# A change to a kernel

A Trainium2 kernel in raw Bass. Each change is traced through the code before it is run; then its result is given, and at the end why.

## The inputs

From the reference program:

~~~python
D_MODEL = 1024
BATCH = 1
SEQ = 512
DEPTH = 2
N_MIXERS = 2
QK_DIM = 64
V_DIM = 2 * QK_DIM
N_HEADS = D_MODEL // V_DIM
ROPE_DIM = QK_DIM // 4
ROPE_THETA = 500000.0
Q_BLOCK = 128
POOL_WINDOWS = (2, 4, 8, 16)
N_POOL_GROUPS = len(POOL_WINDOWS)
POOL_GROUP = D_MODEL // N_POOL_GROUPS
D_FF = 4 * D_MODEL
EPS = 1e-6
LAMBDA_STD = 0.1
kernel_name = "hybrid_diffattn_multiscale_pool_encoder"
_drawn_inputs = setup_inputs
def setup_inputs(seed: int = 0) -> dict:
    key = jax.random.key(seed)
    ks = jax.random.split(key, 20)
    n_attn = (DEPTH + N_MIXERS - 1) // N_MIXERS
    n_pool = DEPTH // N_MIXERS
    f32 = jnp.float32
    nrm = lambda k, shape, s: jax.random.normal(k, shape, f32) * s
    x = jax.random.normal(ks[0], (BATCH, SEQ, D_MODEL), f32)
    offsets = jax.random.randint(ks[1], (BATCH, 1), 0, 4096, dtype=jnp.int32)
    positions = (offsets + jnp.arange(SEQ, dtype=jnp.int32)[None, :]).astype(jnp.int32)
    return {
        "x": x,
        "positions": positions,
        "norm_mix": 1.0 + nrm(ks[2], (DEPTH, D_MODEL), 0.05),
        "norm_mlp": 1.0 + nrm(ks[3], (DEPTH, D_MODEL), 0.05),
        "attn_w_qkv": nrm(ks[4], (n_attn, D_MODEL, 3 * D_MODEL), D_MODEL ** -0.5),
        "attn_w_o": nrm(ks[5], (n_attn, N_HEADS * V_DIM, D_MODEL), (N_HEADS * V_DIM) ** -0.5),
        "attn_q_gain": 1.0 + nrm(ks[6], (n_attn, QK_DIM), 0.05),
        "attn_k_gain": 1.0 + nrm(ks[7], (n_attn, QK_DIM), 0.05),
        "attn_lam_q1": nrm(ks[8], (n_attn, QK_DIM), LAMBDA_STD),
        "attn_lam_k1": nrm(ks[9], (n_attn, QK_DIM), LAMBDA_STD),
        "attn_lam_q2": nrm(ks[10], (n_attn, QK_DIM), LAMBDA_STD),
        "attn_lam_k2": nrm(ks[11], (n_attn, QK_DIM), LAMBDA_STD),
        "attn_sub_gain": 1.0 + nrm(ks[12], (n_attn, V_DIM), 0.05),
        "pool_w": nrm(ks[13], (n_pool, N_POOL_GROUPS, POOL_GROUP, POOL_GROUP), POOL_GROUP ** -0.5),
        "pool_scale": 0.5 + nrm(ks[14], (n_pool, D_MODEL), 0.05),
        "mlp_w1": nrm(ks[15], (DEPTH, D_MODEL, D_FF), D_MODEL ** -0.5),
        "mlp_w2": nrm(ks[16], (DEPTH, D_FF, D_MODEL), D_FF ** -0.5),
    }
def setup_inputs(seed=0):
    import zlib
    import numpy as np
    out = dict(_drawn_inputs(seed))
    spreads = {}
    factors = {'attn_lam_k1': 8.0, 'attn_lam_q2': 8.0}
    for name, (base, spread) in spreads.items():
        noise = np.random.default_rng([zlib.crc32(name.encode()), seed]).standard_normal(out[name].shape)
        drawn = base * np.exp(spread * noise) if base else spread * noise
        out[name] = __import__('jax').numpy.asarray(drawn.astype(out[name].dtype))
    for name, factor in factors.items():
        out[name] = (out[name] * factor).astype(out[name].dtype)
    return out
~~~

## The kernel

This version passes the check below. Parts that the changes do not touch are left out, as marked.

~~~python
import math
from contextlib import ExitStack
import numpy as np
import concourse.bass as bass
from concourse import mybir
F32 = mybir.dt.float32
F32R = mybir.dt.float32r
I32 = mybir.dt.int32
ALU = mybir.AluOpType
ACT = mybir.ActivationFunctionType
AX = mybir.AxisListType
P = 128
D = 1024
S = 512
DFF = 4096
QK = 64
VD = 128
NH = D // VD
# ... lines 19 to 27 left out
BANK = 512
SLAB = 8 * BANK
PIECE = SLAB // 4
FB = 512
NB = DFF // FB
CH = FB // P
# ... lines 34 to 52 left out
def filler_steps():
    at = {(u // 2, u % 2): u * 11 // 16 for u in range(2 * F_V)}
    at |= {(F_V + u // 2, u % 2): 11 + u * 7 // 8 for u in range(2 * (F_Y - F_V))}
    for f in range(F_Y, F_END):
        at |= {(f, u): step for u, (step, _) in enumerate(W_O_PARTS[f - F_Y])}
# ... lines 58 to 76 left out
SIDE_NO = {(what, n): k for k, (_, what, n) in enumerate(SIDE)}
# ... lines 78 to 87 left out
NP = len(PRODUCTS)
P1, P7, P6, P5, P2, P3, P4 = range(NP)
PRODUCT_BANK = (4, 6, 0, 2, 4, 6, 2)
BANK_FREED = {P2: P1, P3: P7, P4: P5}
# ... lines 92 to 96 left out
PLAIN_HOME = {B11: 0, B12: 1, B21: 2, B22: 3}
PIECES = (B11, B12, B21, B22)
PIECE_FREED = {B11: P1, B12: P7, B21: P2, B22: P3}
# ... lines 100 to 102 left out
UNITS = ((0, 0), (1, 0), (2, 0), (3, 0), (2, 1), (3, 1), (0, 1), (1, 1))
NU = len(UNITS)
SUM_HOME = {(0, 0): P2, (1, 0): P4, (1, 1): P1, (0, 1): P3}
# ... lines 106 to 114 left out
def y_at(b):
    return before_block(b, 2 * NP, NU)
def w2_at(b):
    return before_block(b, NP, len(PLAIN_ORDER))
def u_at(b):
    return before_block(b, len(U_ORDER), CH)
# ... lines 121 to 124 left out
def build_trunk(nc, x, positions, norm_mix, norm_mlp, w_qkv, w_o, q_gain, k_gain, lam_q1, lam_k1,
                lam_q2, lam_k2, sub_gain, pool_w, pool_scale, w1, w2, out):
    ctx = ExitStack()
    with ctx:
# ... lines 129 to 167 left out
        u_raw, u_hi, s_raw, s_hi, a11_lo = inside(
            qk_region, ("u_raw", [P, CH, S], F32), ("u_hi", [P, CH, S], F32R), ("s_raw", [P, 4, 2, HALF_T], F32),
            ("s_hi", [P, 3, 2, HALF_T], F32R), ("a11_lo", [P, 2, HALF_T], F32R))
        u_lo, _, s_lo = inside(qk_region, ("u_lo", [P, CH, S], F32R), ("u_hi_again", [P, CH, S], F32R),
# ... lines 172 to 175 left out
        (val0,) = inside(v_region, ("val0", [P, 2, NT, BANK], F32R))
        (x_nat,) = inside(v_region, ("x_nat", [P, NT, D], F32))
        acc = inside(v_region, *[(f"acc{i}", [P, 2, BANK], F32) for i in range(NP)])
        late = v_region + NP * 4 * 1024
        t_shape = [P, 2, BANK]
# ... lines 181 to 189 left out
        b_hi = inside(w_at[1], *[(f"b_hi{k}", t_shape, F32R) for k in range(4)])
        w2_raw = dict(zip(PIECES, lb)) | {T3: lb[1], T1: lt1, T2: lt2, T4: lt4}
        w2_lo = dict(zip(PIECES, lb_lo)) | {T3: lb_lo[1], T1: lt1_lo, T2: lt2_lo, T4: lt4_lo}
        early, later = slice(0, HALF_T), slice(HALF_T, S)
        u_part = {A11: u_raw[:, 0:2, early], "A21": u_raw[:, 0:2, later], A12: u_raw[:, 2:4, early],
                  A22: u_raw[:, 2:4, later]} | {n: s_raw[:, k, :, :] for k, n in enumerate(S_ORDER)}
        u_part_hi = {A11: u_hi[:, 0:2, early], S3: u_hi[:, 0:2, later], A12: u_hi[:, 2:4, early],
                     A22: u_hi[:, 2:4, later], S1: s_hi[:, 0, :, :], S2: s_hi[:, 1, :, :], S4: s_hi[:, 2, :, :]}
        u_part_lo = {A11: a11_lo[:], A12: u_lo[:, 2:4, early], A22: u_lo[:, 2:4, later]}
        u_part_lo |= {n: s_lo[:, k, :, :] for k, n in enumerate(S_ORDER)}
# ... lines 200 to 214 left out
        (val1,) = inside(x_region, ("val1", [P, 2, NT, BANK], F32R))
# ... lines 216 to 248 left out
        pair = [ctx.enter_context(nc.psum_tensor(f"pair{k}", [P, 2, BANK], F32)) for k in range(2)]
        bank = [pair[k // 2][:, k % 2, :] for k in range(4)]
        bank += [ctx.enter_context(nc.psum_tensor(f"bank{k}", [P, BANK], F32)) for k in range(4, 8)]
# ... lines 252 to 263 left out
        stored = [sem(f"stored{k}") for k in range(4)]
# ... lines 265 to 309 left out
        y_ready = sem("y_ready")
        y_added = sem("y_added")
# ... lines 312 to 322 left out
        xo_added = sem("xo_added")
# ... lines 324 to 355 left out
        def sum_part(unit):
            t, nh = unit
            return acc[SUM_HOME[t // 2, nh]][:, t % 2, :]
# ... lines 359 to 362 left out
        def reach(t):
            b0, b1 = max(t * P - PAD, 0), min(t * P + P + PAD, S)
            c0 = b0 - (t * P - PAD)
            return b0, b1, slice(c0, c0 + b1 - b0)
        def turn_dst(what, n):
# ... lines 368 to 371 left out
            return qkT_hi[n % 2][:, "qk".index(what), :], qkT_lo[n % 2][:, "qk".index(what), :]
# ... lines 373 to 380 left out
        def piece(slab, k):
            if slab < WO0:
                n0 = PROJ[slab][0] * D + PROJ[slab][1] * BANK
                return w_qkv.rearrange("(c p) n -> p c n", p=P)[:, 2 * k:2 * k + 2, n0:n0 + BANK]
# ... lines 385 to 391 left out
        def w2_piece(b, n):
            layer, j = divmod(b, NB)
            f0 = j * FB + (int(n[1]) - 1) * 2 * P
            n0 = (int(n[2]) - 1) * BANK
            return w2[layer][f0:f0 + 2 * P, n0:n0 + BANK].rearrange("(k p) n -> p k n", p=P)
        block = ctx.enter_context(nc.Block())
        @block.sync
        def _(sp):
            xv = x.rearrange("a (t p) d -> p (a t) d", p=P)
            for t in range(NT):
                sp.dma_start(x_nat[:, t, :], xv[:, t, :]).then_inc(x_loaded[t], 16)
                sp.dma_start(raw[t][:].rearrange("p (a b) -> p a b", a=2), piece(0, t)).then_inc(raw_loaded[t], 16)
            def load(slab, k, src, width=PIECE):
                sp.wait_ge(w_lo_done, slab * 4 + (k - 3))
                dst = raw[k][:, 0:width]
                if len(src.shape) == 3:
                    dst = dst.rearrange("p (a b) -> p a b", a=src.shape[1])
                sp.dma_start(dst, src).then_inc(raw_loaded[k], 16)
            for s in range(1, MLP0):
                for k in range(4):
                    load(s, k, piece(s, k))
            def load_w1(b, ks):
                for k in ks:
                    load(w1_slab(b), k, w1_piece(b, k))
            def load_pool(ks):
                for k in ks:
                    load(POOLS, k, piece(POOLS, k), 2 * GW)
            def load_w2(b):
                for n in (B11, B12, B22, B21) if b == 0 else PIECES:
                    if b == 0:
                        sp.wait_ge(wo_ready, 2 * NC)
                    elif first(b):
                        sp.wait_ge(y_ready, y_at(b))
                    else:
                        sp.wait_ge(y_ready, y_at(b - 1) + 2 * PIECE_FREED[n] + 2)
                    sp.dma_start(w2_raw[n][:], w2_piece(b, n)).then_inc(w2_loaded[n], 16)
            load_w1(0, range(4))
            load_w1(1, range(4))
            load_w2(0)
            for b in range(2 * NB - 1):
                if b == NB - 2:
                    load_pool((0, 1))
                    load_w2(b + 1)
                    load_pool((2, 3))
                    load_w1(NB, (0, 1))
                    load_w1(NB, (2, 3))
                    load_w1(NB + 1, (0, 1))
                    load_w2(NB)
# ... lines 440 to 455 stand in the diff
            links = [0]
            def link(ins):
                links[0] += 1
                ins.then_inc(pool_chain, 1)
                pool.wait_ge(pool_chain, links[0])
            g.memset(minus_half[:], -0.5).then_inc(consts, 1)
            g.memset(ones[:], 1.0).then_inc(consts, 1)
            link(g.memset(ident[:], 0.0))
            g.affine_select(out=ident[:], in_=ident[:], compare_op=ALU.not_equal, fill=1.0, base=0,
                            pattern=[[-1, P]], channel_multiplier=1).then_inc(consts, 1)
            pool.wait_ge(pos_loaded, 16)
            g.tensor_copy(pos_rows[0:NT, :], posi[0:NT, :]).then_inc(pos_rows_ready, 1)
            pool.wait_ge(consts, 1)
            for i in range(HALF):
                freq = g.memset(inv_freq[:, i:i + 1], float(np.float32(THETA ** (-2.0 * i / ROPE))))
            link(freq)
            T = [ropet[:, n, :] for n in range(16)]
            ang, whole, rem, low, turns_, part, cnt = T[4], T[5], T[6], T[7], T[8], T[9], T[10]
            MAGIC = 1.5 * 2.0 ** 23
            TWO_PI = 2.0 * math.pi
            LIMIT = 3.1415925
            def round_to(dst, src, scale=1.0):
                link(g.tensor_scalar(dst, src, scale, MAGIC, ALU.mult, ALU.add))
                link(g.tensor_scalar(dst, dst, -MAGIC, None, ALU.add))
            def split12(c):
                m, e = math.frexp(c)
                a = math.ldexp(round(m * 2 ** 12), e - 12)
                return a, float(np.float32(c - a))
            def axpy(dst, c, a, b, scaled=T[12]):
                link(g.tensor_scalar(scaled, a, c, None, ALU.mult))
                link(g.tensor_tensor(dst, scaled, b, ALU.add))
            def angle_digits():
# ... lines 488 to 495 left out
            def fraction(dst, count, unit):
                frac = unit / TWO_PI
# ... lines 498 to 502 left out
            def angle_turns():
                link(g.tensor_tensor(turns_, turns_, T[11], ALU.add))
# ... lines 505 to 510 left out
            def angle_reduced():
# ... lines 512 to 515 left out
                for n, shift in enumerate((0.0, math.pi / 2)):
                    link(g.tensor_scalar(T[n], low, shift, None, ALU.add))
# ... lines 518 to 520 left out
            def rope_tables():
                pool.wait_ge(rope_act, 1)
                pool.wait_ge(rope_loaded, 16 * 2)
                for n in range(2):
                    for table, src in ((rope_s[n], T[2]), (rope_c[n], T[3])):
                        sv = src.rearrange("p (t i) -> p t i", i=HALF)
# ... lines 527 to 541 left out
            def qk_root(n):
# ... lines 543 to 546 left out
                if n >= 2 * NT:
                    link(root)
                    half, which, t = n // 8, n // 4 % 2, n % 4
                    r = qk_r[:, n % 2, :].rearrange("p (h m) -> p h m", m=2).unsqueeze(3).to_broadcast([P, 4, 2, QK])
                    dst = qkn[:, 4 * half:4 * half + 4, which, t, :].rearrange("p h (m d) -> p h m d", m=2)
# ... lines 552 to 578 left out
            def norm_sums(m):
                for c in range(SUMMED[m]):
# ... lines 581 to 588 left out
                    g.tensor_tensor(nsum[:], first_sum, nsq[:, c % 4, :], ALU.add).then_inc(n_summed, 1)
# ... lines 590 to 592 left out
            def w2_sum(b, n):
                if n == T1:
                    pool.wait_ge(w2_loaded[B11], 16 * (b + 1))
                    pool.wait_ge(w2_loaded[B12], 16 * (b + 1))
                    if not first(b):
                        pool.wait_ge(y_ready, y_at(b - 1) + 2 * P3 + 2)
                    one, two = B12, B11
                elif n == T3:
# ... lines 601 to 603 left out
                elif n == T2:
                    one, two = B22, T1
                else:
                    pool.wait_ge(w2_loaded[B21], 16 * (b + 1))
                    pool.wait_ge(t_done, t_at(b) + 3)
                    if not first(b):
                        pool.wait_ge(y_ready, y_at(b - 1) + 2 * P4 + 2)
                    one, two = T2, B21
                g.tensor_tensor(w2_raw[n][:], w2_raw[one][:], w2_raw[two][:], ALU.subtract).then_inc(t_done, 1)
            def band(gi):
# ... lines 614 to 631 left out
                for t in (0, 1, NT - 1):
                    b0, b1, cols = reach(t)
                    part_f, part_hi = band_f[:, band_tile(t), cols], band_hi[:, gi, band_tile(t), cols]
                    link(g.tensor_tensor(part_f, part_f, inv_cnt[:, b0:b1], ALU.mult))
                    link(g.tensor_copy(part_hi, part_f))
                    if t in (0, NT - 1):
                        link(g.tensor_tensor(band_lo[:, gi, t // (NT - 1), cols], part_f, f32(part_hi), ALU.subtract))
# ... lines 639 to 662 left out
        def _(act):
# ... lines 664 to 666 left out
            def split_hi(s, k, slot):
# ... lines 668 to 672 left out
                for c in range(2):
                    cols = slice(c * BANK, (c + 1) * BANK)
                    last = a.activation(w_hi[slot][:, k * PIECE + c * BANK:k * PIECE + (c + 1) * BANK], raw[k][:, cols],
                                        ACT.Copy, scale=in_col[:, 2 * k + c:2 * k + c + 1])
                last.then_inc(w_hi_done, 1)
            def w1_hi(b, k):
# ... lines 679 to 681 left out
                else:
                    act.wait_ge(h1_ready, CH * b)
                a.activation(w_hi[0][:, k * PIECE:(k + 1) * PIECE], raw[k][:], ACT.Copy).then_inc(w_hi_done, 1)
            def pool_w_hi(k):
                act.wait_ge(raw_loaded[k], POOLS * 16 + 16)
                act.wait_ge(y_ready, y_at(NB - 1))
                a.activation(pw_hi[:, k, :], raw[k][:, 0:2 * GW], ACT.Copy).then_inc(w_hi_done, 1)
            def w2_hi(b, n):
                if n in PIECES:
                    act.wait_ge(w2_loaded[n], 16 * (b + 1))
                else:
                    act.wait_ge(t_done, t_at(b) + T_ORDER.index(n) + 1)
                if plain(b):
                    home = PLAIN_HOME[n]
                    act.wait_ge(y_ready, y_at(b - 1) + 2 * (P2, P3, P4, P5)[home] + 2)
                else:
                    home = HI_HOME[n]
                    if n in (B21, B22, T4):
                        act.wait_ge(y_ready, y_at(b) + 2 * (P1, P7, P6)[home] + 2)
                    elif not first(b):
                        act.wait_ge(y_ready, y_at(b - 1) + 2 * (P2, P3, P4, P5)[home] + 2)
                a.activation(b_hi[home][:], w2_raw[n][:], ACT.Copy).then_inc(w2_hi_done, 1)
            def h_hi(n):
                t, half = n // 2, n % 2
                act.wait_ge(x_in_turned, n + 1)
                a.activation(hT_hi[:, 4 * half:4 * half + 4, t * P:(t + 1) * P],
                             bank[4 + n % 4][:].rearrange("p (c t) -> p c t", c=4), ACT.Copy)\
                    .then_inc(h_hi_done, 1)
            for t in range(NT):
# ... lines 711 to 718 left out
                if t == 1:
                    for n, gain in enumerate((q_gain, k_gain)):
# ... lines 721 to 726 left out
            def qk_copy(n, src, tile):
# ... lines 728 to 732 left out
                a.activation(qs[n % 4][:], src[:], ACT.Copy, scale=in_r[:, n % NT:n % NT + 1]).then_inc(qk_copied, 1)
            def v_hi_part(half, t, src, tile):
                act.wait_ge(proj_done, tile + 1)
                if half:
                    act.wait_ge(qk_ready, 4 * NT)
                a.activation(val[half][:, 0, t, :], src[:], ACT.Copy, scale=in_r[:, t:t + 1]).then_inc(v_hi_done, 1)
# ... lines 739 to 798 left out
            for i in range(LAST + 1):
# ... lines 800 to 812 left out
                for f in range(F_Y):
                    if TAKE[f] == i and f < F_V:
                        qk_copy(2 * NT + f, bank[6 + f % 2], NT * AHEAD + f)
                    elif TAKE[f] == i:
# ... lines 817 to 830 left out
            def norm_square(m, c):
# ... lines 832 to 834 left out
                elif m:
# ... lines 836 to 842 left out
            def square(b, f):
                act.wait_ge(z_done, b * CH + f + 1)
                a.activation(u_raw[:, f, :], u_raw[:, f, :], ACT.Square).then_inc(u_done, 1)
            def part_hi(b, n):
                if n in S_ORDER:
                    act.wait_ge(s_done, s_at(b) + S_ORDER.index(n) + 1)
                else:
                    act.wait_ge(u_done, CH * b + (2 if n == A11 else CH))
# ... lines 851 to 899 left out
            def plain_up(b):
# ... lines 901 to 907 left out
                for f in range(CH):
                    square(b, f)
                    act.wait_ge(u_done, b * CH + f + 1)
                    a.activation(u_hi[:, f, :], u_raw[:, f, :], ACT.Copy).then_inc(u_hi_done, 1)
# ... lines 912 to 949 left out
        def _(dve):
# ... lines 951 to 957 left out
            def h_lo(n):
                t, half = n // 2, n % 2
                dve.wait_ge(h_hi_done, n + 1)
                dst = slice(4 * half, 4 * half + 4), slice(t * P, (t + 1) * P)
                v.tensor_tensor(hT_lo[:, dst[0], dst[1]], bank[4 + n % 4][:].rearrange("p (c t) -> p c t", c=4),
                                f32(hT_hi[:, dst[0], dst[1]]), ALU.subtract).then_inc(h_lo_done, 1)
            def split_lo(s, k, slot):
                dve.wait_ge(w_hi_done, s * 4 + (k + 1))
                if s >= WO0:
                    cols = slice(k * PIECE, (k + 1) * PIECE)
                    v.tensor_tensor(w_lo[slot][:, cols], raw[k][:], f32(w_hi[slot][:, cols]), ALU.subtract)\
                        .then_inc(w_lo_done, 1)
                    return
                for c in range(2):
                    cols = slice(k * PIECE + c * BANK, k * PIECE + (c + 1) * BANK)
                    last = v.scalar_tensor_tensor(w_lo[slot][:, cols], raw[k][:, c * BANK:(c + 1) * BANK],
                                                  in_col[:, 2 * k + c:2 * k + c + 1], f32(w_hi[slot][:, cols]),
                                                  ALU.mult, ALU.subtract)
                last.then_inc(w_lo_done, 1)
            def w1_lo(b, k):
                split_lo(w1_slab(b), k, 0)
# ... lines 979 to 982 left out
            def w2_low(b, n):
                if plain(b):
                    home, order = PLAIN_HOME[n], PLAIN_ORDER
# ... lines 986 to 989 left out
                dve.wait_ge(w2_hi_done, w2_at(b) + order.index(n) + 1)
                v.tensor_tensor(w2_lo[n][:], w2_raw[n][:], f32(b_hi[home][:]), ALU.subtract).then_inc(w2_lo_done, 1)
# ... lines 992 to 994 left out
            def input_squares(t):
                dve.wait_ge(x_loaded[t], 16)
                v.tensor_tensor_reduce(out=x_sq[:, t, :], in0=x_nat[:, t, :], in1=x_nat[:, t, :], scale=1.0, scalar=0.0,
                                       op0=ALU.mult, op1=ALU.add, accum_out=in_ss[:, t:t + 1]).then_inc(sq_done, 1)
# ... lines 999 to 1015 left out
            v.tensor_scalar(in_v[:], in_ss[:], 1.0 / D, EPS, ALU.mult, ALU.add).then_inc(v_done, 1)
            def finish_columns():
                dve.wait_ge(lam_act, 1)
                link(v.tensor_tensor(neg_lam[:], lam_e[:, 1:2], lam_e[:, 0:1], ALU.subtract))
                link(v.tensor_scalar(neg_lam[:], neg_lam[:], -LAMBDA_INIT, None, ALU.add))
# ... lines 1021 to 1024 left out
            def qk_sum(n):
# ... lines 1026 to 1028 left out
                link(v.tensor_reduce(qk_ss[:, n % 2, :], qsq[n % 2][:].rearrange("p (g d) -> p g d", d=QK), AX.X, ALU.add))
                v.tensor_scalar(qk_v[:, n % 2, :], qk_ss[:, n % 2, :], 1.0 / QK, EPS, ALU.mult, ALU.add)\
                    .then_inc(qk_v_done, 1)
            def qk_norm(n):
                half, which, t = n // 8, n // 4 % 2, n % 4
# ... lines 1034 to 1038 left out
                dst = qkn[:, 4 * half:4 * half + 4, which, t, :].rearrange("p h (m d) -> p h m d", m=2)
# ... lines 1040 to 1047 left out
                last = v.tensor_tensor(dst[:, :, :, HALF:ROPE], rc[:, :, :, HALF:ROPE], rs[:, :, :, 0:HALF], ALU.add)
                last.then_inc(qk_ready, 1)
            def v_lo_part(half, t, src):
                dve.wait_ge(v_hi_done, NT * half + t + 1)
                v.scalar_tensor_tensor(val[half][:, 1, t, :], src[:], in_r[:, t:t + 1], f32(val[half][:, 0, t, :]),
                                       ALU.mult, ALU.subtract)\
                    .then_inc(v_lo_done, 1)
            def turn_lo(what, n):
                hi, lo = turn_dst(what, n)
                src = turn_bank(what, n)[:]
                if what == "map":
                    dve.wait_ge(turn_kept, n + 1)
                    v.tensor_tensor(lo, src, f32(hi), ALU.subtract).then_inc(turn_lo_done, 1)
                    return
                dve.wait_ge(side_kept, SIDE_NO[what, n] + 1)
                v.scalar_tensor_tensor(lo, src, turn_scale(what), f32(hi), ALU.mult, ALU.subtract)\
# ... lines 1064 to 1067 left out
            lam_sum = [v.tensor_tensor_reduce(out=lam_t[:, n, :], in0=lam_in[:, 2 * n, :],
                                              in1=lam_in[:, 2 * n + 1, :], scale=1.0, scalar=0.0,
                                              op0=ALU.mult, op1=ALU.add,
# ... lines 1071 to 1098 left out
            def o_keep(n):
# ... lines 1100 to 1103 left out
                v.tensor_reduce(oc[:, h % 2, 2 * pair * VD:(2 * pair + 2) * VD].rearrange("p (t d) -> p t d", t=2),
                                bank[5][:].rearrange("p (t m d) -> p t d m", t=2, m=2), AX.X, ALU.add)\
# ... lines 1106 to 1113 left out
            def combine(i):
                q = i % 2
                dve.wait_ge(mix_known, i + 1)
                v.scalar_tensor_tensor(probs[q][:, 0, :], probs[q][:, 1, :], mixc[:, q, :], probs[q][:, 0, :],
                                       ALU.mult, ALU.add).then_inc(a_done, 1)
            for i in range(LAST + 1):
# ... lines 1120 to 1136 left out
                if i >= 7 and (i - 7) % NT == 0:
# ... lines 1138 to 1141 left out
                    link(v.tensor_reduce(o_ss[:], osq[:].rearrange("p (t d) -> p t d", t=NT), AX.X, ALU.add))
                    if h:
                        dve.wait_ge(o_normed, h)
                    v.scalar_tensor_tensor(o_v[:], o_ss[:], 1.0 / VD, o_sq[:], ALU.mult, ALU.add).then_inc(o_v_done, 1)
# ... lines 1146 to 1154 left out
            def add_wo(c):
                dve.wait_ge(wo_ready, NC + c + 1)
                dve.wait_ge(y_kept, c + 1)
                v.tensor_tensor(xT[:, c, :], y_part[:, c, :], bank[c][:], ALU.add).then_inc(wo_added, 1)
# ... lines 1159 to 1168 left out
            def norm_v(m):
                dve.wait_ge(n_stat, NT * (m + 1))
                v.tensor_scalar(st_v[:, 0:NT], bank[(7 + 4 * ((m + 1) // 2)) % 8][:, 0:NT], 1.0 / D, EPS, ALU.mult, ALU.add)\
                    .then_inc(n_v, 1)
            def hidden(b, f):
                dve.wait_ge(h1_ready, b * CH + f + 1)
                v.scalar_tensor_tensor(u_raw[:, f, :], up_bank(b, f)[:], 0.0, r_bc[:], ALU.max, ALU.mult)\
                    .then_inc(z_done, 1)
            def part_sum(b, n):
                done = s_at(b) + S_ORDER.index(n)
                if n == S3:
                    dve.wait_ge(u_done, CH * b + 2)
                    one, two, op = A11, "A21", ALU.subtract
                elif n == S1:
                    dve.wait_ge(u_done, CH * b + CH)
                    one, two, op = "A21", A22, ALU.add
                elif n == S2:
# ... lines 1186 to 1191 left out
            def part_lo(b, n):
                dve.wait_ge(u_hi_done, u_at(b) + U_ORDER.index(n) + 1)
# ... lines 1194 to 1196 left out
            def gather(b, idx, tt):
                done = 2 * idx + tt + 1
                dve.wait_ge(y_ready, y_at(b) + done)
                src = bank[(PRODUCT_BANK[idx] + tt + 4 * (b // NB)) % 8][:]
                dst = acc[idx][:, tt, :]
                if first(b):
                    last = v.tensor_copy(dst, src)
                else:
                    dve.wait_ge(y_added, y_at(b - 1) + done)
                    last = v.tensor_tensor(dst, dst, src, ALU.add)
                last.then_inc(y_added, 1)
            def up_phase(b):
                if first(b):
                    norm_v(2 * (b // NB))
                    w2_low(b, B11)
                    if b:
                        w2_low(b, T3)
                        w2_low(b, T2)
                        w1_lo(b + 1, 0)
                    dve.wait_ge(n_rbc, b // NB + 1)
                    hidden(b, 0)
                else:
                    w1_lo(b, 2)
                    w1_lo(b, 3)
# ... lines 1221 to 1223 left out
                    w1_lo(b + 1, 0)
                    w2_low(b, T2)
                    hidden(b, 0)
                    w1_lo(b + 1, 1)
                hidden(b, 1)
                if b == NB:
                    w1_lo(b + 1, 1)
                part_sum(b, S3)
                part_lo(b, A11)
                if b == 0:
                    w2_low(b, T3)
                hidden(b, 2)
                part_lo(b, S3)
                hidden(b, 3)
                if b == 0:
                    w2_low(b, T2)
            def down_phase(b):
                part_sum(b, S1)
                part_sum(b, S2)
                part_sum(b, S4)
                part_lo(b, S2)
                if first(b):
                    w2_low(b, T1)
                gather(b, P1, 0)
                part_lo(b, S1)
                gather(b, P1, 1)
                w2_low(b, B21)
                part_lo(b, A12)
                gather(b, P7, 0)
                part_lo(b, S4)
                gather(b, P7, 1)
                w2_low(b, B22)
                gather(b, P6, 0)
                part_lo(b, A22)
                gather(b, P6, 1)
                w2_low(b, T4)
# ... lines 1260 to 1267 stand in the diff
                dve.wait_ge(y_added, y_at(b))
                link(combine_sums(P2, P1, P2))
                yield
                link(combine_sums(P6, P1, P6))
                link(combine_sums(P7, P6, P7))
                yield
                link(combine_sums(P4, P7, P4, ALU.subtract))
                yield
                link(combine_sums(P1, P7, P5))
                yield
                link(combine_sums(P3, P3, P5))
                link(combine_sums(P3, P3, P6))
                yield
            def plain_hidden(b):
                def hidden_lo(f):
                    dve.wait_ge(u_hi_done, u_at(b) + f + 1)
                    v.tensor_tensor(u_lo[:, f, :], u_raw[:, f, :], f32(u_hi[:, f, :]), ALU.subtract)\
                        .then_inc(u_lo_done, 1)
                hidden(b, 0)
                hidden(b, 1)
                hidden_lo(0)
                hidden(b, 2)
                hidden_lo(1)
                hidden(b, 3)
                hidden_lo(2)
                hidden_lo(3)
            def finish_unit(b, n):
                dve.wait_ge(y_ready, y_at(b) + n + 1)
                if b >= NB:
                    dve.wait_ge(xo_added, n + 1)
                dst = sum_part(UNITS[n])
                v.tensor_tensor(dst, dst, bank[(4 + n % 4 + 4 * (b // NB)) % 8][:], ALU.add).then_inc(y_added, 1)
            def add_turned(c):
                dve.wait_ge(xt_turned, c + 1)
                v.tensor_tensor(xT[:, c, :], xT[:, c, :], bank[c % 4][:], ALU.add).then_inc(xt_added, 1)
            def add_old(n):
                dve.wait_ge(xo_turned, n + 1)
                dst = sum_part(UNITS[n])
                v.tensor_tensor(dst, dst, bank[4 + n % 4][:], ALU.add).then_inc(xo_added, 1)
# ... lines 1307 to 1310 left out
            w1_lo(b, 2)
            w1_lo(b, 3)
# ... lines 1313 to 1316 left out
            w1_lo(NB, 0)
            quarters = sums(b)
            next(quarters)
            w1_lo(NB, 1)
# ... lines 1321 to 1323 left out
            finish_unit(b, 0)
            next(quarters)
            finish_unit(b, 1)
            next(quarters)
            finish_unit(b, 2)
            w1_lo(NB, 2)
            finish_unit(b, 3)
            w1_lo(NB, 3)
            finish_unit(b, 4)
# ... lines 1333 to 1336 left out
            finish_unit(b, 5)
            norm_lo(1, 3)
            finish_unit(b, 6)
            finish_unit(b, 7)
            for c in range(4, NC):
                add_turned(c)
            def rest_of_sum():
                for k, c in enumerate((6, 7)):
# ... lines 1345 to 1347 left out
                    v.tensor_tensor(nsq[:, 1, :], nsq[:, 1, :], nsq[:, c % 4, :], ALU.add).then_inc(pool_rest, 1)
                dve.wait_ge(n_summed, ADDED[2])
                dve.wait_ge(pool_rest, 2)
                v.tensor_tensor(nsum[:], nsum[:], nsq[:, 1, :], ALU.add).then_inc(pool_total, 1)
# ... lines 1352 to 1363 left out
            def pool_add(c):
                dve.wait_ge(pooled, c + 1)
                v.scalar_tensor_tensor(xT[:, c, :], bank[(c + 4) % 8][:], gcol[:, 3, c:c + 1], xT[:, c, :],
                                       ALU.mult, ALU.add).then_inc(pool_added, 1)
            norm_v(1)
            norm_lo(1, 6)
            norm_lo(1, 7)
            dve.wait_ge(n_r, 2)
            pool_lo(0)
            pool_lo(1)
            pool_add(0)
            pool_add(1)
            pool_lo(2)
            norm_lo(2, 0)
            pool_add(2)
            norm_lo(2, 1)
            pool_lo(3)
            for c in range(3, NC):
                pool_add(c)
                norm_lo(2, c - 1)
            norm_lo(2, NC - 1)
            for b in range(NB, 2 * NB - 1):
                up_phase(b)
                down_phase(b)
            b = 2 * NB - 1
            w1_lo(b, 2)
            w1_lo(b, 3)
            for n in PLAIN_ORDER:
                w2_low(b, n)
            for _ in sums(b):
                pass
            plain_hidden(b)
            for n in range(3):
                add_old(n)
            finish_unit(b, 0)
            finish_unit(b, 1)
# ... lines 1400 to 1406 stand in the diff
                return nc.tensor.matmul(o, lhsT, rhs, start=start, stop=stop, **kw)
            def three(o, lh, ll, rh, rl_, start, stop):
                mm(o, lh, rh, start=start)
                mm(o, lh, rl_)
                return mm(o, ll, rh, stop=stop)
            pe.wait_ge(consts, 3)
            def turn_in(t):
                pe.wait_ge(x_loaded[t], 16)
                for half in range(2):
                    n = 2 * t + half
                    if n >= 4:
                        pe.wait_ge(h_lo_done, max(H_AT[k] for k in range(n - 3)) + 1)
                    for c in range(4):
                        last = nc.tensor.transpose(bank[4 + n % 4][:, c * P:(c + 1) * P],
                                                   x_nat[:, t, (4 * half + c) * P:(4 * half + c + 1) * P], ident[:])
                    last.then_inc(x_in_turned, 1)
            def project(tile, dst, pieces=range(4)):
                s, t = divmod(tile, NT)
                hi, lo = w_hi[s % 2], w_lo[s % 2]
                for c in range(2 * pieces[0], 2 * pieces[-1] + 2):
                    if t == 0 and c % 2 == 0:
                        pe.wait_ge(w_lo_done, 4 * s + c // 2 + 1)
                    if s == 0 and c % 4 == 0:
                        pe.wait_ge(h_lo_done, H_AT[2 * t + c // 4] + 1)
                    cols = slice(t * P, (t + 1) * P)
                    last = three(dst[:], hT_hi[:, c, cols], hT_lo[:, c, cols],
                                 hi[:, c * BANK:(c + 1) * BANK], lo[:, c * BANK:(c + 1) * BANK],
                                 c == 0, c == NC - 1)
                if pieces[-1] == 3:
                    last.then_inc(proj_done, 1)
            def turn(what, n):
                if what == "map":
                    pe.wait_ge(a_done, n + 1)
                    src = [probs[n % 2][:, 0, t * P:(t + 1) * P] for t in range(NT)]
                elif what == "o":
                    pe.wait_ge(o_normed, n + 1)
                    src = [oc[:, n % 2, t * P:(t + 1) * P] for t in range(NT)]
                else:
                    which = "qk".index(what)
                    pe.wait_ge(qk_ready, 2 * NT * (n // (NH // 2)) + NT * which + NT)
                    src = [qkn[:, n, which, t, :] for t in range(NT)]
# ... lines 1448 to 1455 left out
                for t in range(NT):
                    last = nc.tensor.transpose(turn_bank(what, n)[:, t * P:(t + 1) * P], src[t], ident[:])
# ... lines 1458 to 1471 left out
            for c in range(2):
                mm(bank[0][:], hT_hi[:, c, 0:P], w_hi[0][:, c * BANK:(c + 1) * BANK], start=c == 0)
                mm(bank[0][:], hT_lo[:, c, 0:P], w_hi[0][:, c * BANK:(c + 1) * BANK])
            pe.wait_ge(w_lo_done, 1)
            for c in range(2):
                mm(bank[0][:], hT_hi[:, c, 0:P], w_lo[0][:, c * BANK:(c + 1) * BANK])
# ... lines 1478 to 1490 left out
            def scores(i):
# ... lines 1492 to 1497 left out
                cols = slice(t * P, (t + 1) * P)
                for n, (lhs, rhs) in enumerate(((hi, hi), (hi, lo), (lo, hi))):
                    for m in range(2):
                        rows = slice(m * QK, (m + 1) * QK)
                        last = mm(bank[m][:], lhs[rows, 0, cols], rhs[rows, 1, :], start=n == 0, stop=n == 2)
                last.then_inc(scored, 1)
            def values(i):
                h, t = divmod(i, NT)
                half = h // (NH // 2)
                pe.wait_ge(turn_lo_done, i + 1)
                if t == 0:
                    pe.wait_ge(v_lo_done, NT * (half + 1))
                if t % 2 == 0 and i:
                    pe.wait_ge(o_kept, i // 2)
                cols = slice(h % 4 * VD, (h % 4 + 1) * VD)
                main = t % 2 * 2 * VD
                for k in range(NT):
                    keys = slice(k * P, (k + 1) * P)
                    mm(bank[5][:, main:main + 2 * VD], aT_hi[:, i % 2, keys], val[half][:, :, k, cols],
                       start=k == 0, skip_group_check=True)
                    last = mm(bank[5][:, main:main + VD], aT_lo[:, i % 2, keys], val[half][:, 0, k, cols],
                              stop=k == NT - 1, skip_group_check=True)
                last.then_inc(pv_done, 1)
            def filler(f, part):
                dst = bank[6 + f % 2]
                if part == 0:
# ... lines 1524 to 1526 left out
                    elif F_V <= g < F_Y:
                        pe.wait_ge(v_lo_done, NT + g - F_V + 1)
                    elif g >= F_Y:
# ... lines 1530 to 1545 left out
            def w_o_part(dst, c, k, start, stop):
                slot = (WO0 + k // 4) % 2
                cols = slice(k % 4 * D + c * P, k % 4 * D + (c + 1) * P)
                return three(dst[:], w_hi[slot][:, cols], w_lo[slot][:, cols], oT[k][:, 0, :], oT[k][:, 1, :],
# ... lines 1550 to 1591 left out
            def up_part(b, f, c):
                cols = slice(c * FB + f * P, c * FB + (f + 1) * P)
                return three(up_bank(b, f)[:], w_hi[0][:, cols], w_lo[0][:, cols], hT_hi[:, c, :], hT_lo[:, c, :],
# ... lines 1595 to 1603 left out
            def up(b):
                for k in range(2):
                    pe.wait_ge(w_lo_done, 4 * w1_slab(b) + k + 1)
                    for f in range(CH):
                        if k == 0:
                            idx, tt = ((P6, 0), (P6, 1), (P4, 0), (P4, 1))[f]
                            pe.wait_ge(y_added, y_at(b - 1) + 2 * idx + tt + 1)
# ... lines 1611 to 1613 left out
                for f in range(CH):
                    up_last(b, f)
            def first_tiles(b, cs):
                m = 2 * (b // NB)
                for c in cs:
# ... lines 1619 to 1621 left out
                    for f in range(min(c + 1, CH)):
                        for c2 in range(c + 1) if f == c else (c,):
                            last = up_part(b, f, c2)
                            if f == CH - 1 and c2 % 2:
                                last.then_inc(up_piece, 1)
                            if f == c == CH - 1 and c2 == 2:
                                for t in range(NT):
                                    stat(m, t)
            def first_last(b):
                for f in range(CH):
                    up_last(b, f)
                    if f == b // NB:
                        spread(b // NB)
            def products(b):
                for idx, (left, right) in enumerate(PRODUCTS):
                    hi, lo = u_part_hi[left], u_part_lo[left]
                    for tt in range(2):
                        if tt == 0:
                            order = W2_LO_FIRST if first(b) else W2_LO_ORDER
                            pe.wait_ge(w2_lo_done, w2_at(b) + order.index(right) + 1)
                            pe.wait_ge(u_lo_done, u_at(b) + U_ORDER.index(left) + 1)
                        if idx in BANK_FREED:
                            pe.wait_ge(y_added, y_at(b) + 2 * BANK_FREED[idx] + tt + 1)
                        dst = bank[(PRODUCT_BANK[idx] + tt + 4 * (b // NB)) % 8]
                        cols = slice(tt * P, (tt + 1) * P)
                        for k in range(2):
                            last = three(dst[:], hi[:, k, cols], lo[:, k, cols], b_hi[HI_HOME[right]][:, k, :],
                                         w2_lo[right][:, k, :], k == 0, k == 1)
                        last.then_inc(y_ready, 1)
            def unit(b, n, ks=range(CH)):
                t, nh = UNITS[n]
                dst = bank[(4 + n % 4 + 4 * (b // NB)) % 8]
                if n >= 4 and ks[0] == 0:
                    pe.wait_ge(y_added, y_at(b) + n - 3)
                cols = slice(t * P, (t + 1) * P)
                for k in ks:
                    piece_of = f"B{k // 2 + 1}{nh + 1}"
                    if n == 0:
                        pe.wait_ge(u_lo_done, u_at(b) + k + 1)
                    if n in (0, 4):
                        pe.wait_ge(w2_lo_done, w2_at(b) + PLAIN_ORDER.index(piece_of) + 1)
                    last = three(dst[:], u_hi[:, k, cols], u_lo[:, k, cols], b_hi[PLAIN_HOME[piece_of]][:, k % 2, :],
# ... lines 1664 to 1669 stand in the diff
                unit(b, 0, (3,))
                unit(b, 1, (3,))
            pe.wait_ge(o_kept, 2 * NH)
            w_o_rest((5,), (4, 5, 6))
            w_o_rest(range(4), (7,))
            pe.wait_ge(side_lo_done, len(SIDE))
            w_o_rest((4,), (4, 5, 6, 7))
            w_o_rest((5, 6, 7), (7,))
            def stat(m, t):
                if t == 0:
                    if m == 1:
                        pe.wait_ge(pool_total, 1)
                    else:
                        pe.wait_ge(n_squared, NC * (m + 1))
                        pe.wait_ge(n_summed, ADDED[m + 1])
                dst, cols = bank[(7 + 4 * ((m + 1) // 2)) % 8][:, t:t + 1], slice(t * P, (t + 1) * P)
                last = mm(dst, nsum[:, cols], ones[:, 0:1], start=True, stop=m < 2)
                for c in range(SUMMED[2], NC) if m == 2 else ():
                    last = mm(dst, nsq[:, c % 4, cols], ones[:, 0:1], stop=c == NC - 1)
                last.then_inc(n_stat, 1)
            def spread(n):
                pe.wait_ge(n_diag, NT * (n + 1))
                mm(bank[(6 + 4 * n) % 8][:], ones[:], diag[:], start=True, stop=True).then_inc(n_spread, 1)
            def turn_unit(n):
                t, nh = UNITS[n]
                pe.wait_ge(y_added, y_at(NB - 1) + n + 1)
                src = sum_part((t, nh))
                for cc in range(4):
                    if n == 4:
                        pe.wait_ge(xt_added, cc + 1)
                    last = nc.tensor.transpose(bank[cc][:, t * P:(t + 1) * P], src[:, cc * P:(cc + 1) * P], ident[:])
                    if n in (3, NU - 1):
                        last.then_inc(xt_turned, 1)
            def turn_old(n):
                t, nh = UNITS[n]
                if n < 4:
                    pe.wait_ge(z_done, CH * (2 * NB - 1) + n + 1)
                else:
                    pe.wait_ge(xo_added, n - 3)
                for cc in range(4):
                    last = nc.tensor.transpose(bank[4 + n % 4][:, cc * P:(cc + 1) * P],
                                               xT[:, 4 * nh + cc, t * P:(t + 1) * P], ident[:])
# ... lines 1712 to 1716 left out
            def pool_map(gi, ts=range(NT)):
                for t in ts:
                    for c in range(2):
# ... lines 1720 to 1723 left out
                        cols = slice(t * P, (t + 1) * P)
                        wc = slice(c * GW, (c + 1) * GW)
                        last = three(bank[(2 * gi + t // 2 + 4) % 8][:, t % 2 * GW:(t % 2 + 1) * GW],
                                     hT_hi[:, 2 * gi + c, cols], hT_lo[:, 2 * gi + c, cols],
# ... lines 1728 to 1730 left out
            def windows(c):
                gi = c // 2
                dst = bank[(c + 4) % 8]
                for t in range(NT):
                    b0, b1, cols = reach(t)
                    zc = slice(c % 2 * P, (c % 2 + 1) * P)
                    mm(dst[:, b0:b1], zn_hi[:, gi % 2, t, zc], band_hi[:, gi, band_tile(t), cols], start=t == 0,
                       skip_group_check=True)
                    if t in (0, NT - 1):
                        mm(dst[:, b0:b1], zn_hi[:, gi % 2, t, zc], band_lo[:, gi, t // (NT - 1), cols],
                           skip_group_check=True)
                    last = mm(dst[:, b0:b1], zn_lo[:, gi % 2, t, zc], band_hi[:, gi, band_tile(t), cols],
# ... lines 1743 to 1753 left out
            unit(b, 2)
            turn_unit(0)
            turn_unit(1)
            unit(b, 3)
            turn_unit(2)
            unit(b, 4)
            turn_unit(3)
            unit(b, 5)
            unit(b, 6)
            turn_unit(4)
            turn_unit(5)
            unit(b, 7)
            turn_unit(6)
            pool_map(0, (0, 1))
            turn_unit(7)
            pool_map(0, (2, 3))
            pool_map(1)
            keep_warm(8)
            for t in range(NT):
                stat(1, t)
            pool_map(2)
            pe.wait_ge(n_v, 2)
            pool_map(3)
            pe.wait_ge(band_ready, NG)
            for gi in range(NG):
                if gi == 3:
                    first_tiles(NB, range(2))
                pe.wait_ge(zn_lo_done, NT * (gi + 1))
                windows(2 * gi)
                windows(2 * gi + 1)
            first_tiles(NB, (2, 3))
            first_last(NB)
            products(NB)
            for b in range(NB + 1, 2 * NB - 1):
                up(b)
                products(b)
            b = 2 * NB - 1
            up(b)
            for n in range(3):
                turn_old(n)
            first_units(b)
# ... lines 1795 to 1801 stand in the diff
_ONE_LAYER = {"attn_w_qkv", "attn_w_o", "attn_q_gain", "attn_k_gain", "attn_lam_q1", "attn_lam_k1",
              "attn_lam_q2", "attn_lam_k2", "attn_sub_gain", "pool_w", "pool_scale"}
def kernel(**inputs):
    import concourse.bacc as bacc
    from concourse.bass_utils import run_bass_kernel_spmd
    nc = bacc.Bacc("TRN2", target_bir_lowering=False, num_devices=1, dynamic_dma_scratch_size=1024)
    arrays, args = {}, []
    for name in _INS:
        a = np.ascontiguousarray(inputs[name])
        arrays[f"in_{name}"] = a
        ap = nc.dram_tensor(f"in_{name}", a.shape, mybir.dt.from_np(a.dtype), kind="ExternalInput").ap()
        args.append(ap[0] if name in _ONE_LAYER else ap)
    args.append(nc.dram_tensor("out", (1, S, D), F32, kind="ExternalOutput").ap())
    build_trunk(nc, *args)
    r = run_bass_kernel_spmd(nc, [arrays], core_ids=[0])
    return r.results[0]["out"]
~~~

## The check

Each version is built for the chip and then run in the instruction-level simulator with its race detector on. The run must end, and the outputs must be finite and agree with the reference within bounds. A version can fail by a data race, a semaphore race, a deadlock, NaN or inf, wrong values, a read of memory that it has not written, or a refusal by the build. The simulator fills memory that was never written with NaN and refuses most reads of bytes that still belong to an earlier tile.

## Change 1, to the kernel above

~~~diff
--- before.py
+++ after.py
@@ -440,16 +440,25 @@
                     load_w1(NB + 1, (2, 3))
                 elif b == 2 * NB - 2:
                     load_w2(b + 1)
+                elif b == 0:
+                    load_w2(1)
+                    load_w1(2, range(4))
                 elif b != NB - 1:
                     load_w1(b + 2, (0, 1))
                     load_w2(b + 1)
                     load_w1(b + 2, (2, 3))
             ov = out.rearrange("a (t p) d -> p (a t) d", p=P)
-            for n, (t, nh) in enumerate(UNITS):
+            for n, (t, nh) in enumerate(UNITS[:-1]):
                 sp.wait_ge(y_added, y_at(2 * NB - 1) + n + 1)
                 sp.dma_start(ov[:, t, nh * BANK:(nh + 1) * BANK], sum_part((t, nh))).then_inc(stored[n % 4], 16)
+            t, nh = UNITS[-1]
+            for k in range(2):
+                sp.wait_ge(y_added, y_at(2 * NB - 1) + NU + k)
+                half = slice(k * BANK // 2, (k + 1) * BANK // 2)
+                sp.dma_start(ov[:, t, nh * BANK + half.start:nh * BANK + half.stop], sum_part((t, nh))[:, half])\
+                    .then_inc(stored[3], 16)
             for k in range(4):
-                sp.wait_ge(stored[k], 16 * (NU // 4))
+                sp.wait_ge(stored[k], 16 * (2 if k < 3 else 3))
         @block.gpsimd
         def _(pool):
             g = nc.gpsimd
@@ -1260,8 +1269,8 @@
                 for idx in (P5, P2, P3, P4):
                     gather(b, idx, 0)
                     gather(b, idx, 1)
-                    if b == 0 and idx in (P5, P2):
-                        w1_lo(b + 1, (P5, P2).index(idx))
+                    if b == 0 and idx in (P5, P4):
+                        w1_lo(b + 1, (P5, P4).index(idx))
             def sums(b):
                 def combine_sums(dst, one, two, op=ALU.add):
                     return v.tensor_tensor(acc[dst][:], acc[one][:], acc[two][:], op)
@@ -1400,7 +1409,11 @@
             for n in range(3, NU):
                 add_old(n)
                 finish_unit(b, n - 1)
-            finish_unit(b, NU - 1)
+            for k, half in enumerate((slice(0, BANK // 2), slice(BANK // 2, BANK))):
+                dve.wait_ge(y_ready, y_at(b) + NU + k)
+                dve.wait_ge(xo_added, NU)
+                dst = sum_part(UNITS[NU - 1])[:, half]
+                v.tensor_tensor(dst, dst, bank[(4 + (NU - 1) % 4 + 4 * (b // NB)) % 8][:, half], ALU.add).then_inc(y_added, 1)
         @block.tensor
         def _(pe):
             def mm(o, lhsT, rhs, start=False, stop=False, **kw):
@@ -1664,6 +1677,19 @@
                                  w2_lo[piece_of][:, k % 2, :], k == 0, k == CH - 1)
                 if ks[-1] == CH - 1:
                     last.then_inc(y_ready, 1)
+            def last_unit(b):
+                n = NU - 1
+                t, nh = UNITS[n]
+                dst = bank[(4 + n % 4 + 4 * (b // NB)) % 8]
+                pe.wait_ge(y_added, y_at(b) + n - 3)
+                cols = slice(t * P, (t + 1) * P)
+                for half in (slice(0, BANK // 2), slice(BANK // 2, BANK)):
+                    for k in range(CH):
+                        piece_of = f"B{k // 2 + 1}{nh + 1}"
+                        last = three(dst[:, half], u_hi[:, k, cols], u_lo[:, k, cols],
+                                     b_hi[PLAIN_HOME[piece_of]][:, k % 2, half], w2_lo[piece_of][:, k % 2, half],
+                                     k == 0, k == CH - 1)
+                    last.then_inc(y_ready, 1)
             def first_units(b):
                 unit(b, 0, range(3))
                 unit(b, 1, range(3))
@@ -1795,7 +1821,7 @@
             for n in range(3, NU):
                 turn_old(n)
                 unit(b, n - 1)
-            unit(b, NU - 1)
+            last_unit(b)
 _INS = ["x", "positions", "norm_mix", "norm_mlp", "attn_w_qkv", "attn_w_o", "attn_q_gain", "attn_k_gain",
         "attn_lam_q1", "attn_lam_k1", "attn_lam_q2", "attn_lam_k2", "attn_sub_gain", "pool_w", "pool_scale",
         "mlp_w1", "mlp_w2"]
~~~

### Trace

1. The diff, hunk by hunk.
- Sync loads: a new `b == 0` branch issues `load_w2(1)` and then all four pieces of `load_w1(2, ...)`. Touches `y_ready`, `w_lo_done`, `raw_loaded`, `w2_loaded`.
- Sync stores: unit 7 is stored in two halves of 256 columns, both on `stored[3]`. The final waits become 32, 32, 32, 48.
- `down_phase`: for b = 0, `w1_lo(1, 1)` moves from after the P2 gathers to after the P4 gathers. Touches `w_hi_done`, `w_lo_done`.
- VectorE tail: `finish_unit(b, NU - 1)` becomes two half-width adds. Touches `y_ready`, `xo_added`, `y_added`, one PSUM bank and `sum_part`.
- TensorE: new `last_unit`, two accumulation groups over the column halves of one bank, each incrementing `y_ready`.
- TensorE tail: `last_unit(b)` replaces `unit(b, NU - 1)`.

2. Numbers. NB = 4096/512 = 8, CH = 4, NU = 8, b = 2·8 − 1 = 15, b // NB = 1, n = 7. `UNITS[7]` = (1, 1), so t = 1 and nh = 1. The bank index is (4 + 3 + 4) % 8 = 3. `bank[3]` is `pair[1][:, 1, :]`, 512 fp32 columns, one 2 KiB bank. Write Y for `y_at(15)`.

3. Counts of `y_ready` and `y_added` in the last block. Units 0 to 6 bring `y_ready` to Y+7. In `last_unit` the first half brings it to Y+8 and the second half to Y+9. VectorE waits `y_at(b) + NU + k`: Y+8 for k = 0, Y+9 for k = 1. The two adds bring `y_added` to Y+8 and Y+9. The sync queue waits `y_added >= y_at(2 * NB - 1) + NU + k`, the same values. Each semaphore has one incrementing engine, so each count names one instruction, and both waits can be met.

4. Entry into `bank[3]`. `last_unit` waits `y_added >= Y + n - 3` = Y+4. That value comes from `finish_unit(15, 3)`, which read bank (4 + 3 + 4) % 8 = 3. The previous reader is finished before the first half's matmuls start. The removed `unit(b, 7)` held this same wait (`n >= 4 and ks[0] == 0`) and no other, since the `u_lo_done` and `w2_lo_done` waits apply only for n in (0, 4).

5. Is VectorE's read of the first half ordered against TensorE's writes of the second half? TensorE side:
- `for half in (slice(0, BANK // 2), slice(BANK // 2, BANK)):` contains no `pe.wait_ge`.
- Half 0 issues 4 × 3 = 12 matmuls into `dst[:, 0:256]`, then `last.then_inc(y_ready, 1)` gives Y+8.
- Half 1 follows at once with 12 matmuls into `dst[:, 256:512]`, all 128 partitions, the first with `start` true.

VectorE side, k = 0: it waits `y_ready >= Y+8` and `xo_added >= 8`, then reads `bank[3][:, 0:256]` on all 128 partitions. Neither wait covers half 1, whose completion is Y+9. `xo_added` reaches 8 from `add_old(7)`, which stands before `finish_unit(15, 6)` on VectorE, so it is long met. TensorE does not wait for `y_added >= Y+8` before half 1. The read and the twelve writes are unordered in both directions.

6. Do disjoint columns make that safe? The Trainium skill, "PSUM — Partial Sum Buffer", states that two engines on the same bank and 32-partition quadrant at once raise a collision error even at disjoint columns of the bank. It also states that colliding reads mostly return wrong data, and that guarding must be by bank and quadrant rather than by address. Both accesses cover all four quadrants of bank 3. The kernel is raw Bass, so only the written waits order them. The overlap is also the likely timing: VectorE's preceding add, `finish_unit(15, 6)`, depends on Y+7, so VectorE is free when Y+8 arrives, just as half 1 begins. This is a PSUM bank conflict between a TensorE write and a VectorE read.

7. Does the second `start` spoil the first half's sum? It clears the written bits of the whole bank, but not the data. Half 0's group has ended with its `stop`, and nothing accumulates into columns 0:256 afterwards. The values of half 0 survive, and half 1 begins with its own `start`, so the arithmetic is right.

8. Operands of `last_unit`. `b_hi` has shape [P, 2, BANK], and `[:, k % 2, half]` gives [128, 256], matching `dst[:, half]`. `piece_of` runs B12, B12, B22, B22 for k = 0 to 3, the pieces that `unit(15, 4)` already waited for with nh = 1. The output is fp32 in PSUM, and each VectorE add takes one PSUM input. The two adds write disjoint columns of `acc[P3][:, 1, :]`, after `add_old(7)`, which `xo_added >= NU` orders.

9. Stores. Units 0 to 6 use `stored[n % 4]`: slots 0, 1 and 2 get two stores each (32), and slot 3 gets unit 3 only. The two halves add 32 more to slot 3, total 48, equal to `16 * 3`. Three DMAs share `stored[3]`, but the only wait is on the full 48, which needs every increment. The DRAM ranges are columns 512:768 and 768:1024 of t = 1, disjoint, and each reads the `acc` half that its `y_added` count covers.

10. Load order for b = 0. Can the sync queue now close a cycle? Before the change the order was `load_w1(2, (0, 1))`, `load_w2(1)`, `load_w1(2, (2, 3))`. `load_w2(1)` waits `y_ready >= y_at(0) + 2 * PIECE_FREED[n] + 2`, at most the P3 product of block 0, with P3 = 5. `products(0)` needs `w2_lo_done`, `u_lo_done` and the gathers of P1, P7 and P5 of block 0. None of these depends on slab 2 of w1 in the printed lines. `load_w1(2, k)` waits on the `w_lo_done` count of `w1_lo(1, k)`. For k = 2 and 3 these come from `up_phase(1)`, which issues them first, before anything that needs `w2_loaded` of block 1. No cycle appears on the printed lines. The ScalarE order of `w1_hi` and `w2_hi` is left out.

11. The moved `w1_lo(1, 1)`. It now follows `gather(0, P4, 1)`, the last step of `down_phase(0)`. The order on VectorE stays `w1_lo(1, 0)`, `(1, 1)`, `(1, 2)`, `(1, 3)`, so the counts of `w_lo_done` keep their meaning. The P3 and P4 gathers wait only on TensorE products of block 0, and `up(1)` waits `w_lo_done` for k = 1 after `products(0)` in TensorE order. The move puts `w1_lo(1, 1)`, for which the k = 1 part of `up(1)` and `load_w1(2, 1)` wait, behind the P3 and P4 gathers.

12. Weighing. The counts, shapes and stores close, and no deadlock shows in the printed lines of the load and `w1_lo` reorderings, with the ScalarE order unseen. One fault stands on every schedule as a missing order: VectorE reads `bank[3][:, 0:256]` after Y+8 while TensorE writes `bank[3][:, 256:512]` with no wait between them. The forecast is a data race in the form of a PSUM bank conflict in the last unit, with a smaller chance of a pass if the detector compares only the bytes touched.

Verdict before the run: it fails with a data race (chance of passing: 20 in 100).

### Result

The version failed with a data race.

~~~text
PsumBankConflict: PSUM bank conflict (core 0): DVE READ(pair1) and the earlier PE WRITE(pair1) both use PSUM bank 3, partitions 0-31, and nothing orders them: the earlier instruction is PE instruction #4682 and engine DVE is only synchronized with PE instructions through #4670.
Prior Instruction I-10986 :  PE Matmult out=[dt.float32@pair1_set+768:[[1024, 128], [1, 256]]] in=[dt.float32r@s_b_hi3_118_set+768:[[1024, 128], [1, 256]], dt.float32r@s_u_lo_77_set+1664:[[2048, 128], [1, 128]]] start_tensor_calc=False stop_tensor_calc=True tile_size=(128, 128) tile_position=(0, 0)  update:S[y_ready]++1
Current Instruction I-5447 : DVE TensorTensor wait:S[xo_added]>=8 out=[dt.float32@s_acc5_91_set+512:[[1024, 128], [1, 256]]] in=[dt.float32@s_acc5_91_set+512:[[1024, 128], [1, 256]], dt.float32@pair1_set+512:[[1024, 128], [1, 256]]] op=AluOpType.add  update:S[y_added]++1
~~~

## Trying a fix

Step 5 found this fault, and step 6 its bank rule. PE #4682, at `pair1` element 768, ends half 1; #4670, twelve matmuls earlier, ends half 0. The DVE read starts at 512. Separate banks for the halves supply safety without making TensorE wait for that read.

~~~diff
--- before.py
+++ after.py
@@ -1414,5 +1414,5 @@
                 dve.wait_ge(xo_added, NU)
                 dst = sum_part(UNITS[NU - 1])[:, half]
-                v.tensor_tensor(dst, dst, bank[(4 + (NU - 1) % 4 + 4 * (b // NB)) % 8][:, half], ALU.add).then_inc(y_added, 1)
+                v.tensor_tensor(dst, dst, bank[(4 + (NU - 1) % 4 + 4 * (b // NB) + k) % 8][:, half], ALU.add).then_inc(y_added, 1)
         @block.tensor
         def _(pe):
@@ -1681,8 +1681,9 @@
                 n = NU - 1
                 t, nh = UNITS[n]
-                dst = bank[(4 + n % 4 + 4 * (b // NB)) % 8]
                 pe.wait_ge(y_added, y_at(b) + n - 3)
+                pe.wait_ge(xo_added, 5)
                 cols = slice(t * P, (t + 1) * P)
-                for half in (slice(0, BANK // 2), slice(BANK // 2, BANK)):
+                for h, half in enumerate((slice(0, BANK // 2), slice(BANK // 2, BANK))):
+                    dst = bank[(4 + n % 4 + 4 * (b // NB) + h) % 8]
                     for k in range(CH):
                         piece_of = f"B{k // 2 + 1}{nh + 1}"
~~~

Half 0 stays in bank 3 and half 1 goes to bank 4, so the first add no longer meets a PE write in its bank. Bank 4 was last written by `turn_old(4)` and read by `add_old(4)`, which `xo_added >= 5` covers; that add stands before `finish_unit(b, 3)`, so the new wait closes no cycle. Counts stay the same. The remaining risk is a hidden fault in the final stores or output values. Chance of passing: 92 in 100.

The patched version passed the check.

The pass confirms that banks 3 and 4 remove the conflict in the simulator; the patched version was not run on a chip. The patch cures the fault and gives up no overlap or part of the change. The wait on `xo_added` adds little: `y_added >= Y+4` already comes after `add_old(4)` on VectorE. A TensorE wait on the first add before half 1 would also order the accesses, but would give up their overlap.

## Why change 1 failed

The rule that decides the case is in the Trainium skill, "PSUM — Partial Sum Buffer": two engines must not touch one bank and quadrant at once, even at disjoint columns. Before the change, `finish_unit` read only after the whole unit's single increment. On a chip an overlap raises the collision error with status 1004, and colliding reads mostly return wrong data; this version was not run on one.

The trace in hindsight. Steps 5 and 6 decided it, and both hold. The result settles the doubt in step 12: the detector judges by bank and quadrant, not by bytes touched.

Steps 10 and 11 rested on the left-out ScalarE order of `w1_hi` and `w2_hi` and on left-out lines of `up_phase`; the patched version keeps both reorderings, so they do not deadlock in the simulator. It also keeps the stores of step 9 with the wait on 48.

To carry over. When a matmul result is split into column halves so that evacuation can start early, compute the PSUM bank of each half. If both lie in one bank and quadrant, the reader's wait must cover the last matmul into that bank, or the later half must wait for the read, or it needs another bank whose last reader TensorE has waited for.
